# A change to a kernel

A Trainium2 kernel in raw Bass. Each change is traced through the code before it is run; then its result is given, and at the end why.

## The inputs

From the reference program:

~~~python
D_MODEL = 1024
BATCH = 1
SEQ = 512
DEPTH = 1
CHUNK = 64
EPS = 1e-6
N_BRANCH = 2
CONV_DIM = D_MODEL
CONV_WIDTH = 3
SSM_EXPAND = 2
D_SSM = SSM_EXPAND * D_MODEL
SSM_HEAD_DIM = 64
SSM_HEADS = D_SSM // SSM_HEAD_DIM
SSM_GROUPS = 8
SSM_STATE = 128
SSM_CONV_WIDTH = 4
SSM_CONV_DIM = D_SSM + 2 * SSM_GROUPS * SSM_STATE
DT_MIN = 1e-3
DT_MAX = 1e-1
D_FF = 4 * D_MODEL
N_MOD = 6
N_HEADS_A = 8
HEAD_DIM_A = 64
N_IDX_HEADS = 16
IDX_DIM = 64
TOPK_MAX = 256
N_HEADS_B = 8
QK_NOPE_DIM = 64
QK_ROPE_DIM = 32
V_DIM_B = 64
Q_LORA = 384
KV_LORA = 256
D_MIX = N_HEADS_A * HEAD_DIM_A + N_HEADS_B * V_DIM_B
D_FF_2 = 2816
ROPE_THETA = 10000.0
Q_BLOCK = 128
PROJ_SIZES = (
    N_HEADS_A * HEAD_DIM_A,
    HEAD_DIM_A,
    HEAD_DIM_A,
    N_IDX_HEADS * IDX_DIM,
    IDX_DIM,
    N_IDX_HEADS,
    Q_LORA,
    KV_LORA,
    QK_ROPE_DIM,
)
D_PROJ = sum(PROJ_SIZES)
_drawn_inputs = setup_inputs
def setup_inputs(seed=0):
    out = dict(first_inputs(seed))
    for name, value in second_inputs(seed + 1).items():
        if name != "x":
            out[name + "_2"] = value
    return out
def setup_inputs(seed=0):
    import zlib
    import numpy as np
    out = dict(_drawn_inputs(seed))
    spreads = {}
    factors = {'ssm_conv_b': 8.0,
     'd_skip': 4.972,
     'g_q_lat_2': 5.78,
     'g_kv_lat_2': 3.131,
     'g_ffn2_2': 3.033}
    for name, (base, spread) in spreads.items():
        noise = np.random.default_rng([zlib.crc32(name.encode()), seed]).standard_normal(out[name].shape)
        drawn = base * np.exp(spread * noise) if base else spread * noise
        out[name] = __import__('jax').numpy.asarray(drawn.astype(out[name].dtype))
    for name, factor in factors.items():
        out[name] = (out[name] * factor).astype(out[name].dtype)
    return out
~~~

## The kernel

This version passes the check below. Parts that the changes do not touch are left out, as marked.

~~~python
from contextlib import ExitStack
import numpy as np
import concourse.bass as bass
from concourse import mybir
T = 512
KT = 8
HEADS_A = 8
HEADS_B = 8
IDX_HEADS = 16
TOPK = 128
GROUPS = 8
HID1 = 32
HID2 = 22
PAR = [("b_ada", 48), ("ln1", 8), ("ln2", 8), ("conv_w", 24), ("ssm_w", 128), ("ssm_b", 32),
       ("ssm_norm", 16), ("fnorm", 8), ("gf1", 8), ("gmix", 8), ("gq", 3), ("gkv", 2), ("gf2", 8),
       ("gfin", 8), ("dskip", 16), ("dt_bias", 1), ("a_log", 1)]
PAR_AT = {}
PAR_N = 0
for _name, _n in PAR:
    PAR_AT[_name] = PAR_N
    PAR_N += _n
def cols(start, n=128):
    return list(range(start, start + n))
def units():
    out = []
    def k8(name, cs, k0=0, n=KT):
        out.append([(name, 128 * (k0 + k), cs) for k in range(n)])
    def group(g):
        for i in range(2):
            k8("w_in", cols(7168 + 128 * (2 * g + i)))
        k8("w_in", cols(9216 + 128 * g))
        k8("w_in", cols(10240 + 128 * g))
        for i in range(2):
            k8("w_in", cols(5120 + 128 * (2 * g + i)))
# ... lines 35 to 60 left out
    def ffn(gate, up, down):
        for i in range(HID2):
            k8(gate, cols(128 * i))
            k8(up, cols(128 * i))
        for j in range(8):
            for k0, n in ((0, 8), (8, 8), (16, 6)):
                k8(down, cols(128 * j), k0, n)
# ... lines 68 to 91 left out
    def __init__(self, sem):
        self.sem, self.n, self.todo = sem, 0, []
    def put(self, what, after=(), mark=True):
        waits = [a for a in after if a is not None]
        if mark:
            self.n += 1
        self.todo.append((what, waits, (self.sem, 1) if mark else None))
        return (self.sem, self.n)
    def dma(self, out, in_, slot, after=()):
        waits = [a for a in after if a is not None]
        slot.n += 16
        self.todo.append((lambda e: e.dma_start(out, in_), waits, (slot.sem, 16)))
        return (slot.sem, slot.n)
    def wait(self, *after):
        self.todo.append((None, [a for a in after if a is not None], None))
    def play(self, eng):
        had = {}
        for what, waits, signal in self.todo:
            for sem, count in waits:
                if had.get(sem, 0) < count:
                    eng.wait_ge(sem, count)
                    had[sem] = count
            if what is not None:
                i = what(eng)
                if signal is not None:
                    i.then_inc(signal[0], signal[1])
class Slot:
    def __init__(self, sem):
        self.sem, self.n = sem, 0
class Split:
    def __init__(self, hi, lo):
        self.hi, self.lo, self.ready = hi, lo, []
def program(nc, d, probe=None, upto=99):
    F, R, I32 = mybir.dt.float32, mybir.dt.float32r, mybir.dt.int32
    ALU, ACT, AX = mybir.AluOpType, mybir.ActivationFunctionType, mybir.AxisListType
    N_UNITS = d["w"].shape[0]
    SIZES = [len(u) for u in units()]
    ctx = ExitStack()
    with ctx:
        def sb(name, shape, dt=F):
            return ctx.enter_context(nc.sbuf_tensor(name, shape, dt))
        def sem(name):
            return ctx.enter_context(nc.semaphore(name))
# ... lines 135 to 139 left out
        WORDS = 52304
        RING = 5
        UAT = WORDS - 8192
        RAT = UAT - 2048 * RING
        BASE = nc.sbuf_base
        placed = []
        UAT = WORDS - 8192
        def area(at, n, dt=F):
            assert at + n <= (WORDS if at >= RAT else RAT), (at, n)
            placed.append(nc.alloc_sbuf_tensor_at(f"a{len(placed)}", [128, n], dt, offset=BASE + 4 * at))
            return placed[-1][:, :]
        PS = ctx.enter_context(nc.psum_tensor("PS", [128, 8, 512], F))
        bank = [PS[:, b, :] for b in range(8)]
        def P(name, i, n=1):
            return par[:, PAR_AT[name] + i:PAR_AT[name] + i + n]
        def split_at(at):
            return Split(area(at, 512, R), area(at + 512, 512, R))
        U = [split_at(UAT + 1024 * k) for k in range(KT)]
        def mm(out, lhsT, rhs, start, stop, after=(), mark=False):
            return pe.put(lambda e: e.matmul(out, lhsT, rhs, start=start, stop=stop), after, mark)
        def tr(out, in_, after=(), mark=False, k=128):
            return pe.put(lambda e: e.transpose(out, in_, ident[0:k, 0:k]), after, mark)
        def acti(out, in_, func, after=(), scale=None, bias=None, accum=None):
            kw = {}
            if scale is not None:
                kw["scale"] = scale
            if bias is not None:
                kw["bias"] = bias
            if accum is not None:
                kw["accum_out"] = accum
            return act.put(lambda e: e.activation(out, in_, func, **kw), after)
        def tt(lane, out, a, b, op, after=()):
            return lane.put(lambda e: e.tensor_tensor(out, a, b, op), after)
        def ts(lane, out, a, s1, op0, after=(), s2=None, op1=None):
            if op1 is None:
                return lane.put(lambda e: e.tensor_scalar(out, a, s1, None, op0), after)
            return lane.put(lambda e: e.tensor_scalar(out, a, s1, s2, op0, op1), after)
        def stt(lane, out, a, s, b, op0, op1, after=(), accum=None):
            if accum is None:
                return lane.put(lambda e: e.scalar_tensor_tensor(out, a, s, b, op0, op1), after)
            return lane.put(lambda e: e.scalar_tensor_tensor(out, a, s, b, op0, op1, accum_out=accum),
                            after)
        def memset(lane, out, v, after=()):
            return lane.put(lambda e: e.memset(out, v), after)
        def to_split(s, src, after, free=(), lane=None):
            h = acti(s.hi, src, ACT.Copy, list(after) + list(free))
            lo = tt(lane or dve, s.lo, src, s.hi.bitcast(F), ALU.subtract, [h] + list(after) + list(free))
            s.ready = [h, lo]
            return lo
        W_RAW = [area(RAT + 2048 * i, 1024) for i in range(RING)]
        W_LO = [area(RAT + 2048 * i, 1024, R) for i in range(RING)]
        W_HI = [area(RAT + 2048 * i + 1024, 1024, R) for i in range(RING)]
# ... lines 192 to 195 left out
        def load(u):
            while len(loaded) < min(u + 1, N_UNITS):
                v = len(loaded)
                i, n = v % RING, 128 * SIZES[v]
                gone = [used[v - RING]] if v >= RING else []
                loaded.append(sp.dma(W_RAW[i][:, 0:n], d["w"][v, :, 0:n], w_slot[i], gone))
        def need(u):
            while len(split) < min(u + 1, N_UNITS):
                v = len(split)
                i, n = v % RING, 128 * SIZES[v]
                h = acti(W_HI[i][:, 0:n], W_RAW[i][:, 0:n], ACT.Copy, [loaded[v]])
                lane = pool if v in to_pool else dve
                lo = tt(lane, W_LO[i][:, 0:n], W_RAW[i][:, 0:n], W_HI[i][:, 0:n].bitcast(F), ALU.subtract, [h])
                split.append([h, lo])
        def ahead():
            u = len(used)
            load(u + RING - 1)
            need(u + 3)
            return u
# ... lines 215 to 218 left out
        def next_bank():
            b = Gemm.banks[Gemm.turn % len(Gemm.banks)]
            Gemm.turn += 1
            return b
        def cell(u, blk, x, out, first, last, after, mark):
            wh, wl = (w[u % RING][:, 128 * blk:128 * blk + 128] for w in (W_HI, W_LO))
            mm(out, wh, x.hi, first, False, split[u][0:1] + x.ready + list(after))
            mm(out, wh, x.lo, False, False)
            return mm(out, wl, x.hi, False, last, split[u][1:], mark)
        def product(xs, b=None, first=True, last=True):
            u = ahead()
            b = next_bank() if b is None else b
            for k, x in enumerate(xs):
                start, end = first and k == 0, k == len(xs) - 1
                done = cell(u, k, x, bank[b], start, last and end, Gemm.free[b] if start else (), end)
            used.append(done)
            return b, done
        def side(n, xs, bs=None):
            u = ahead()
            bs = bs or [next_bank() for _ in range(n)]
            got = [None] * n
            for k, x in enumerate(xs):
                for i in range(n):
                    end = k == len(xs) - 1
                    got[i] = cell(u + i, k, x, bank[bs[i]], k == 0, end,
                                  Gemm.free[bs[i]] if k == 0 else (), end)
            used.extend(got)
            return list(zip(bs, got))
        def rsqrt(x, at, after):
            n = x.shape[-1]
            y, a, b = (small[:, at + i * n:at + (i + 1) * n] for i in range(3))
            t = ts(dve, y.bitcast(I32), x.bitcast(I32), -0.5, ALU.mult, after, 1597463007.0, ALU.add)
            for _ in range(3):
                t = tt(dve, a, y, y, ALU.mult, [t])
                t = stt(dve, b, a, -0.5, x, ALU.mult, ALU.mult, [t])
                t = stt(dve, y, b, 1.5, y, ALU.add, ALU.mult, [t])
            return y, t
        def column_sums(sq, b, after, out, free=()):
            for c in range(4):
                t = tr(bank[b][:, 128 * c:128 * c + 128], sq[:, 128 * c:128 * c + 128],
                       list(after) + list(free), mark=c == 3)
            return dve.put(lambda e: e.tensor_reduce(
                out, bank[b].rearrange("p (a n) -> p a n", a=4), AX.X, ALU.add), [t])
        def broadcast(r, b, after, free=()):
            for c in range(4):
                t = mm(bank[b][:, 128 * c:128 * c + 128], r[:, c:c + 1].broadcast_to([128, 128]), ident[:, :],
                       True, True, list(after) + list(free) + [t_ident], c == 3)
            return t
        one_off = [0]
        def once(lane, out, in_, after=()):
            one_off[0] += 1
            return lane.dma(out, in_, Slot(sem(f"in{one_off[0]}")), after)
        MOD, MODB, G1, G2, DSK, GATE1, TINY, FNG = 0, 48, 96, 104, 112, 128, 136, 200
        X = [area(19456 + 1024 * c, 1024) for c in range(4)]
        TH = [area(24592, 512), area(25104, 512)]
        SILU = area(24592, 1024)
        cB = area(29456, 1024)
        Y2 = [area(30992, 512), area(31504, 512)]
        SQ = [area(32016, 512), area(32528, 512)]
        SQ2 = area(32016, 1024)
        STAGE = [area(1024 * i, 1024) for i in range(16)]
# ... lines 280 to 290 left out
        def mod(m, j, w, t_w, on=None):
            acc = small[:, MOD + 8 * m + j:MOD + 8 * m + j + 1]
            if on is None:
                return stt(dve, w, w, 0.5, cB, ALU.mult, ALU.mult, [t_w, t_c2], accum=acc)
            t = tt(on, w, w, cB, ALU.mult, [t_w, t_c2])
            return acti(w, w, ACT.Copy, [t], scale=0.5, accum=acc)
# ... lines 297 to 314 left out
        for k in range(KT):
            for c in range(4):
                t_t = tr(bank[4 + k % 4][:, 128 * c:128 * c + 128], X[c][:, 128 * k:128 * k + 128],
                         [t_n[c], t_ident] + t_un[k - 4:k - 3] * (k > 3), c == 3)
            t_m = [mod(m, k, STAGE[2 * k + m], t_ada[2 * k + m], pool if m and k % 2 else None) for m in range(2)]
            sh, sc = (small[:, MODB + 8 * m + k:MODB + 8 * m + k + 1] for m in range(2))
            g = small[:, G1 + k:G1 + k + 1]
            t1 = [tt(dve, small[:, MODB + 8 * m + k:MODB + 8 * m + k + 1],
                     small[:, MOD + 8 * m + k:MOD + 8 * m + k + 1], P("b_ada", 8 * m + k), ALU.add,
                     [t_m[m], t_par]) for m in range(2)]
            t2 = stt(dve, g, sc, 1.0, P("ln1", k), ALU.add, ALU.mult, [t1[1]])
            un = TH[k % 2]
            t_un.append(acti(un, bank[4 + k % 4], ACT.Identity, [t_t, t2, t1[0], t_c2] + t_lo[k - 2:k - 1] * (k > 1),
                             scale=g, bias=sh))
            t_lo.append(to_split(U[k], un, [t_un[k]], lane=pool if k % 2 == 0 else dve))
            if k in (1, 3, 5, 7):
                need(k // 2)
        Y = [split_at(1024 * k) for k in range(KT)]
        PC = [area(8192 + 512 * j, 512) for j in range(8)]
        PSB = [area(12288 + 512 * j, 512) for j in range(8)]
        XS = [[area(16384 + 1024 * i + 512 * n, 512) for n in range(2)] for i in range(2)]
        BT, CT = area(18432, 512), area(18944, 512)
        ABC = [area(19456 + 2048 * i, 2048).rearrange("p (h n) -> p h n", h=4) for i in range(2)]
        XP = [area(23552 + 520 * i, 520) for i in range(2)]
        Z = [area(25616 + 512 * i, 512) for i in range(2)]
        FB = area(26640, 1024).rearrange("p (i n) -> p i n", i=2)
        SO = area(27664, 768)
        XDT = [area(28432 + 512 * i, 512) for i in range(2)]
        XE = [area(29456 + 768 * i, 768) for i in range(2)]
        TMP = area(33040, 384)
        TOK = area(33424, 448).rearrange("p (a h) -> p a h", a=14)
        PAIRS = [(0, 1), (0, 2), (0, 3), (1, 2), (1, 3), (2, 3)]
        t_zero = [memset(pool, XP[i][:, 0:3], 0.0) for i in range(2)]
        t_dsk = ts(dve, small[:, DSK:DSK + 16], P("dskip", 0, 16), 0.5, ALU.mult, [t_par])
        ada_left = [(m, j) for m in range(2, 6) for j in range(8)]
        ada_slot = [Slot(sem(f"ada{i}")) for i in range(2)]
        ada_sum = []
        def more_ada():
            if len(ada_sum) < len(ada_left):
                i = len(ada_sum)
                m, j = ada_left[i]
                w = area((17408, 27664)[i % 2], 1024)
                t = sp.dma(w, d["ada"][8 * m + j], ada_slot[i % 2], ada_sum[i - 2:i - 1] if i > 1 else ())
                ada_sum.append(mod(m, j, w, t, pool if i % 2 else None))
        steps = {}
        def step_sizes(b, t):
            H = 32
            tmp = [area(8192 + 512 * i, 512)[0:H, :] for i in range(16)]
            x, a, u, z, z2, q, p, DT, DA, A, FX = tmp[:11]
            E = area(8192 + 512 * 11, 768)[0:H, :]
            xb = [small[0:H, 208 + i:209 + i] for i in range(8)]
            was = [t_lo[7], t_lo[6]] + t_m
            tx = acti(x, bank[b][0:H, :], ACT.Identity, [t, t_par] + was, bias=P("dt_bias", 0)[0:H])
            Gemm.free[b] = [tx]
            ta = acti(a, x, ACT.Abs, [tx])
            tu = acti(u, a, ACT.Exp, [ta], scale=-1.0)
            yield
            ea = acti(xb[0], P("a_log", 0)[0:H], ACT.Exp, [t_par])
            yield
            t1 = ts(dve, q, u, 2.0, ALU.add, [tu])
            t2 = dve.put(lambda e: e.reciprocal(p, q), [t1])
            t3 = tt(dve, z, u, p, ALU.mult, [t2])
            t4 = tt(dve, z2, z, z, ALU.mult, [t3])
            t5 = ts(dve, q, z2, 1 / 17, ALU.mult, [t4])
            yield
            for n in (15, 13, 11, 9, 7, 5, 3):
                if n == 9:
                    yield
                t5 = stt(dve, q, q, 1 / n, z2, ALU.add, ALU.mult, [t5])
            t6 = stt(dve, p, q, 1.0, z, ALU.add, ALU.mult, [t5])
            yield
            t7 = ts(dve, a, x, 0.0, ALU.max, [tx, tu])
            t8 = stt(dve, DT, p, 2.0, a, ALU.mult, ALU.add, [t6, t7])
            t9 = ts(dve, DA, DT, xb[0], ALU.mult, [t8, ea], -1.0, ALU.mult)
            for i in range(4):
                c = slice(128 * i, 128 * i + 128)
                t = dve.put(lambda e, c=c: e.tensor_tensor_scan(
                    A[:, c], ones[0:H, :], DA[:, c], 0.0, ALU.mult, ALU.add), [t9, t_ones])
            t_a = t
            yield
            t_dt8 = ts(dve, x, DT, 0.125, ALU.mult, [t7, t8])
            t_f = acti(FX, A, ACT.Exp, [t_a])
            tot = [A[:, 128 * i + 127:128 * i + 128] for i in range(4)]
            s01 = tt(dve, xb[1], tot[0], tot[1], ALU.add, [t_a])
            s12 = tt(dve, xb[2], tot[1], tot[2], ALU.add, [t_a])
            s02 = tt(dve, xb[3], xb[1], tot[2], ALU.add, [s01])
            over = {(0, 1): tot[0], (1, 2): tot[1], (2, 3): tot[2], (0, 2): xb[1], (1, 3): xb[2],
                    (0, 3): xb[3]}
            for n, (i, j) in enumerate(PAIRS):
                t_e = acti(E[:, 128 * n:128 * n + 128], A[:, 128 * i:128 * i + 128], ACT.Exp,
                           [t_a, s02, s12], scale=-1.0, bias=over[i, j])
            yield
            slot = Slot(sem("scr"))
            t_scr = [sp.dma(d["scr"][0:H], A, slot, [t_a]), sp.dma(d["scr"][H:2 * H], FX, slot, [t_f])][-1]
            tb = bank[5].rearrange("p (a h) -> p a h", h=H)
            rows = [x[:, 128 * i:128 * i + 128] for i in range(4)] +                    [A[:, 128 * i:128 * i + 128] for i in range(4)] +                    [E[:, 128 * i:128 * i + 128] for i in range(6)]
            for n, row in enumerate(rows):
                t = tr(tb[:, n, :], row, [t_dt8, t_a, t_e, t_ident], n == 13, k=H)
            t_tok = acti(TOK, tb[:, 0:14, :], ACT.Copy, [t])
            steps["scr"], steps["tok"] = t_scr, t_tok
        xp_free, acc_free, th_free = [[], []], [[], []], [[], []]
        def conv_tile(n, b, t, dst, dst_free, i, out):
            xp, th = XP[i], TH[i]
            w = [P("ssm_w", 32 * k + n) for k in range(4)]
            tc = acti(xp[:, 3:515], bank[b], ACT.Copy, [t] + xp_free[i])
            t1 = acti(dst, bank[b], ACT.Identity, [t, t_par] + dst_free, scale=w[3], bias=P("ssm_b", n))
            Gemm.free[b] = [t1]
            t2 = ts(pool, th, xp[:, 2:514], w[2], ALU.mult, [tc, t_zero[i], t_par] + th_free[i])
            t2 = tt(pool, dst, dst, th, ALU.add, [t1, t2])
            yield
            t3 = stt(dve, dst, xp[:, 1:513], w[1], dst, ALU.mult, ALU.add, [t2])
            t4 = stt(dve, dst, xp[:, 0:512], w[0], dst, ALU.mult, ALU.add, [t3])
            xp_free[i] = [t4]
            t5 = acti(th, dst, ACT.Tanh, [t4], scale=0.5)
            yield
            t6 = stt(dve, dst, th, 1.0, dst, ALU.add, ALU.mult, [t5])
            th_free[i] = [t6]
            out.append(t6)
        def conv_branch(j, b, t):
            i = j % 2
            xp, ccs, acc = XP[i], TH[i], Y2[i]
            was = t_lo[6:8] if j < 2 else []
            tc = acti(ccs, bank[b], ACT.Copy, [t] + th_free[i] + was)
            Gemm.free[b] = [tc]
            b, t = yield
            tm = tt(dve, xp[:, 3:515], bank[b], ccs, ALU.mult, [t, tc] + xp_free[i])
            Gemm.free[b], th_free[i] = [tm], [tm]
            w = [P("conv_w", 8 * k + j) for k in range(3)]
            t1 = ts(dve, acc, xp[:, 3:515], w[2], ALU.mult, [tm, t_par] + acc_free[i] + was)
            t2 = stt(dve, acc, xp[:, 2:514], w[1], acc, ALU.mult, ALU.add, [t1, t_zero[i]])
            t3 = stt(dve, acc, xp[:, 1:513], w[0], acc, ALU.mult, ALU.add, [t2])
            xp_free[i] = [t3]
            b, t = yield
            t4 = tt(dve, acc, bank[b], acc, ALU.mult, [t, t3])
            Gemm.free[b] = [t4]
            h = acti(Y[j].hi, acc, ACT.Copy, [t4])
            yield
            lo = tt(dve, Y[j].lo, acc, Y[j].hi.bitcast(F), ALU.subtract, [h])
            Y[j].ready, acc_free[i] = [h, lo], [lo]
            yield
        first = side(4, U, [0, 1, 2, 3])
        load(len(used) + RING - 1)
        sizing = step_sizes(*first[0])
        next(sizing)
        before = None
        for j in range(8):
            made = first[1:] if j == 0 else []
            branch = conv_branch(j, *(made[0] if made else product(U)))
            next(branch)
            if before is not None:
                next(before)
            more_ada()
            next(sizing, None)
            branch.send(made[1] if made else product(U))
            more_ada()
            next(sizing, None)
            branch.send(made[2] if made else product(U))
            more_ada()
            next(sizing, None)
            before = branch
        next(before)
        for _ in sizing:
            pass
        D, O, TT, YD, YO = 3, 4, 5, 6, 7
        abc_slot = [Slot(sem(f"abc{i}")) for i in range(2)]
        fb_slot = Slot(sem("fb"))
        xs_ready, xs_free = [[[], []], [[], []]], [[], []]
        b_ready, c_ready, bc_free = [], [], []
        turns = [0]
        z_ready, z_free = [None, None], [[], []]
        m_ready = {}
        free = {"abc": [[], []], "fb": [], "so": [], "xdt": [[], []], "xe": [[], []], "y2": [[], []],
                "sq": [], "tmp": [], "D": [], "O": [], "T": [], "YD": [], "YO": []}
        abc_ready, fb_ready = {}, {}
        def load_abc(g):
            abc_ready[g] = sp.dma(ABC[g % 2].rearrange("p h n -> p (h n)"),
                                  d["scr"][4 * g:4 * g + 4].rearrange("h n -> (h n)").partition_broadcast(128),
                                  abc_slot[g % 2], [steps["scr"]] + free["abc"][g % 2])
        def load_fb(g):
            for r in range(2):
                src = d["scr"][32 + 4 * g + r:32 + 4 * g + 4:2].partition_broadcast(64)
                fb_ready[g] = sp.dma(FB[64 * r:64 * r + 64], src, fb_slot, [steps["scr"]] + free["fb"])
        def decay(g, r):
            e = ABC[g % 2][:, r, :].rearrange("p (a n) -> p a n", a=4)
            neg = TOK[:, 4:8, 4 * g + r].unsqueeze(2).broadcast_to([128, 4, 128])
            t1 = tt(pool, e, e, neg, ALU.subtract, [abc_ready[g], steps["tok"]])
            t2 = pool.put(lambda p: p.affine_select(e, e, [[0, 4], [1, 128]], ALU.is_ge, -1e30, base=0,
                                                    channel_multiplier=-1), [t1])
            m_ready[g, r] = acti(ABC[g % 2][:, r, :], ABC[g % 2][:, r, :], ACT.Exp, [t2])
        def scan(g):
            B, C, X = BT, CT, XS[g % 2]
            for i in range(4):
                c = slice(128 * i, 128 * i + 128)
                t_d = mm(bank[D][:, c], B[:, c], C[:, c], True, True, [b_ready[-1], c_ready[-1]] + free["D"], i == 3)
            mm(bank[O][:, 0:384], B[:, 0:128], C[:, 128:512], True, True, free["O"])
            mm(bank[O][:, 384:512], B[:, 256:384], C[:, 384:512], True, True)
            t_o = mm(bank[TT][:, 0:256], B[:, 128:256], C[:, 256:512], True, True, free["T"], True)
            bc_free[:] = [t_o]
            t_s = acti(SO[:, 0:512], bank[O], ACT.Copy, [t_o] + free["so"])
            free["O"] = [t_s]
            t_s = acti(SO[:, 512:768], bank[TT][:, 0:256], ACT.Copy, [t_o])
            free["T"] = [t_s]
            xdt_ready = []
            for i, (b, name) in enumerate(((YD, "YD"), (YO, "YO"))):
                for c in range(4):
                    t = tr(bank[b][:, 128 * c:128 * c + 128], X[i][:, 128 * c:128 * c + 128],
                           [xs_ready[g % 2][i][-1], t_ident] + free[name], c == 3)
                for r in range(2):
                    h = 4 * g + 2 * i + r
                    td = tt(dve, XDT[i].rearrange("p (c r n) -> p c r n", c=4, r=2)[:, :, r, :],
                            bank[b].rearrange("p (c r n) -> p c r n", c=4, r=2)[:, :, r, :],
                            TOK[:, 0:4, h].unsqueeze(2).broadcast_to([128, 4, 64]), ALU.mult,
                            [t, steps["tok"]] + free["xdt"][i])
                free[name] = [td]
                xdt_ready.append(td)
            yield
            xe_ready = []
            for i in range(2):
                for r in range(2):
                    h = 4 * g + 2 * i + r
                    for s, (n0, n) in enumerate(((0, 3), (3, 2), (5, 1))):
                        src = XDT[i][:, 128 * s + 64 * r:128 * s + 64 * r + 64]
                        tp = tt(pool, XE[i].rearrange("p (n r m) -> p n r m", n=6, r=2)[:, n0:n0 + n, r, :],
                                src.unsqueeze(1).broadcast_to([128, n, 64]),
                                TOK[:, 8 + n0:8 + n0 + n, h].unsqueeze(2).broadcast_to([128, n, 64]),
                                ALU.mult, [xdt_ready[i], steps["tok"]] + free["xe"][i])
                xe_ready.append(tp)
            mr = []
            for r in range(4):
                m = ABC[g % 2][:, r, :]
                mr.append(tt(dve, m, m, bank[D], ALU.mult, [m_ready[g, r], t_d]))
            free["D"] = [mr[3]]
            yield
            y_ready, s_ready = [], []
            for i in range(2):
                for c in range(4):
                    for r in range(2):
                        cs = slice(128 * c, 128 * c + 128)
                        t_yd = mm(bank[YD][64 * r:64 * r + 64, cs],
                                  XDT[i][:, 128 * c + 64 * r:128 * c + 64 * r + 64],
                                  ABC[g % 2][:, 2 * i + r, cs], True, True,
                                  [mr[2 * i + 1]] + free["YD"], c == 3 and r == 1)
                at = {(0, 1): 0, (0, 2): 128, (0, 3): 256, (2, 3): 384, (1, 2): 512, (1, 3): 640}
                for j in range(1, 4):
                    for s in range(j):
                        n = PAIRS.index((s, j))
                        t_yo = mm(bank[YO][:, 128 * j - 128:128 * j], XE[i][:, 128 * n:128 * n + 128],
                                  SO[:, at[s, j]:at[s, j] + 128], s == 0, s == j - 1,
                                  [xe_ready[i], t_s] + free["YO"], j == 3 and s == 2)
                free["xdt"][i], free["xe"][i] = [t_yd, xe_ready[i]], [t_yo]
                y = Y2[i]
                t1 = tt(dve, TMP, bank[YO][:, 0:384], FB[:, i, 128:512], ALU.mult, [t_yo, fb_ready[g]])
                free["YO"] = [t1]
                t2 = stt(dve, y, X[i], small[:, DSK + 2 * g + i:DSK + 2 * g + i + 1], bank[YD],
                         ALU.mult, ALU.add, [t_yd, t_dsk] + free["y2"][i])
                free["YD"] = [t2]
                t3 = tt(dve, y[:, 128:512], y[:, 128:512], TMP, ALU.add, [t1, t2])
                t4 = tt(dve, y, y, Z[i], ALU.mult, [t3, z_ready[i]])
                z_free[i] = [t4]
                y_ready.append(t4)
                s_ready.append(acti(SQ[i], y, ACT.Square, [t4] + free["sq"]))
                if i == 0:
                    yield
            free["so"], free["abc"][g % 2], free["fb"] = [t_yo], [t_yd], [t1]
            xs_free[g % 2] = [t2]
            yield
            t5 = tt(dve, SQ[1], SQ[0], SQ[1], ALU.add, s_ready)
            ss = small[:, TINY:TINY + 4]
            t6 = column_sums(SQ[1], TT, [t5], ss, free["T"])
            t7 = ts(dve, ss, ss, 1 / 256, ALU.mult, [t6], 4e-6, ALU.add)
            r, t8 = rsqrt(ss, TINY + 4, [t7])
            yield
            t9 = broadcast(r, TT, [t8])
            t10 = [stt(dve, Y2[i], Y2[i], P("ssm_norm", 2 * g + i), bank[TT], ALU.mult, ALU.mult, [t9])
                   for i in range(2)]
            free["T"], free["sq"] = t10, [t6]
            outs = [Y[(2 * g + i) % 8] for i in range(2)]
            h = [acti(outs[i].hi, Y2[i], ACT.Copy, [t10[i]] + y_gone) for i in range(2)]
            yield
            for i in range(2):
                lo = tt(dve, outs[i].lo, Y2[i], outs[i].hi.bitcast(F), ALU.subtract, [h[i]] + y_gone)
                free["y2"][i], outs[i].ready = [lo], [h[i], lo]
        class Late:
            conv = iter(())
            scan = iter(())
        def group_units(g, other):
            for n in range(6):
                b, t = product(U)
                i = turns[0] % 2
                turns[0] += 1
                if n < 4:
                    tile = (2 * g, 2 * g + 1, 16 + g, 24 + g)[n]
                    dst = (XS[g % 2] + [BT, CT])[n]
                    out = (xs_ready[g % 2] + [b_ready, c_ready])[n]
                    work = conv_tile(tile, b, t, dst, xs_free[g % 2] if n < 2 else bc_free, i, out)
                else:
                    work = z_tile(n - 4, i, b, t)
                next(work)
                next(Late.conv, None)
                if n == 0:
                    next(Late.scan, None)
                next(other, None)
                next(work, None)
                Late.conv = work
                if n >= 2:
                    decay(g, n - 2)
                if n == 4 and g + 1 < GROUPS:
                    load_abc(g + 1)
                if n == 5:
                    load_fb(g)
                more_ada()
            Late.scan = other
        def z_tile(k, i, b, t):
            th = TH[i]
            t1 = acti(th, bank[b], ACT.Tanh, [t] + th_free[i], scale=0.5)
            yield
            z_ready[k] = stt(dve, Z[k], th, 1.0, bank[b], ALU.add, ALU.mult, [t1] + z_free[k])
            Gemm.free[b], th_free[i] = [z_ready[k]], [z_ready[k]]
        load_abc(0)
        y_gone = []
        free["y2"] = [acc_free[0], acc_free[1]]
        free["T"], free["D"] = [steps["tok"]], Gemm.free[3]
        group_units(0, iter(()))
        while len(ada_sum) < len(ada_left):
            more_ada()
        xs_free[1] = ada_sum[-2:]
        bc_free[:] = []
        free["xe"] = [ada_sum[-2:], ada_sum[-2:]]
        free["so"], free["xdt"] = ada_sum[-2:], [ada_sum[-2:], ada_sum[-2:]]
        scanning = scan(0)
        t_conv = []
        for j in range(8):
            b, t = product(Y)
            if j == 7:
                y_gone = [t]
            t_conv.append(acti(PC[j], bank[b], ACT.Copy, [t]))
            Gemm.free[b] = [t_conv[j]]
            if j == 0:
                next(Late.conv, None)
            if j < 5:
                next(scanning, None)
        next(scanning)
        Late.scan = scanning
        group_units(1, iter(()))
        for g in range(2, 5):
            group_units(g, scan(g - 1))
        next(Late.scan, None)
        next(Late.conv, None)
        t_half = []
        for j in range(8):
            b, t = product(Y)
            t_half.append(acti(PSB[j], bank[b], ACT.Copy, [t]))
            Gemm.free[b] = [t_half[j]]
        y_gone = [t]
        for g in range(5, 8):
            group_units(g, scan(g - 1))
        scanning = scan(7)
        GS = [area(20480 + 512 * j, 512) for j in range(8)]
        t_mod = tt(dve, small[:, MODB + 16:MODB + 48], small[:, MOD + 16:MOD + 48], P("b_ada", 16, 32),
                   ALU.add, ada_sum[-2:] + [t_par])
        t_g1 = ts(dve, small[:, GATE1:GATE1 + 8], small[:, MODB + 16:MODB + 24], 0.5, ALU.mult, [t_mod])
        t_g2 = stt(dve, small[:, G2:G2 + 8], small[:, MODB + 32:MODB + 40], 1.0, P("ln2", 0, 8),
                   ALU.add, ALU.mult, [t_mod])
        pc_ready, gs_ready = [], []
        for j in range(16):
            b, t = product(U)
            i = j % 2
            if j < 8:
                t1 = acti(TH[i], bank[b], ACT.Tanh, [t] + th_free[i], scale=0.5)
                Gemm.free[b] = [t1]
                t2 = stt(dve, PC[j], TH[i], 1.0, PC[j], ALU.add, ALU.mult, [t1, t_conv[j]])
                th_free[i] = [t2]
                pc_ready.append(t2)
            else:
                t1 = acti(GS[j - 8], bank[b], ACT.Tanh, [t] + abc_gone, scale=0.5)
                Gemm.free[b] = [t1]
                gs_ready.append(t1)
            if j == 0:
                next(Late.scan, None)
                next(Late.conv, None)
            next(scanning, None)
            if j == 6:
                abc_gone = free["abc"][0] + free["abc"][1]
        u_gone = [t]
        RES = [area(16384 + 512 * j, 512) for j in range(8)]
        gone = xs_free[0] + xs_free[1] + bc_free + abc_gone
        t_r = [once(sp, RES[j], d["x"][j], gone) for j in range(8)]
        MT = [TH[0], TH[1]]
        MX = U
        mt_free = [th_free[0], th_free[1]]
        for j in range(8):
            b, t = product(Y)
            m = MT[j % 2]
            t1 = tt(dve, m, bank[b], PSB[j], ALU.add, [t, t_half[j]] + mt_free[j % 2])
            Gemm.free[b] = [t1]
            t2 = stt(dve, m, GS[j], 1.0, m, ALU.add, ALU.mult, [t1, gs_ready[j]])
            t3 = tt(dve, m, m, PC[j], ALU.add, [t2, pc_ready[j]])
            mt_free[j % 2] = [to_split(MX[j], m, [t3], u_gone)]
        SQA = [area(26624 + 512 * i, 512) for i in range(2)]
        SQT = [area(27648 + 512 * i, 512) for i in range(2)]
        RB, RB1 = area(28672, 512), area(29184, 512)
        TM = [area(30208 + 512 * i, 512) for i in range(7)]
        HID = [split_at(1024 * i) for i in range(16)] + [split_at(20480 + 1024 * i) for i in range(6)]
        tm_free = [[] for _ in range(7)]
        sqt_free = [[], []]
        sqa_free = [[], []]
        rb_free = []
        r_ready = [None] * 8
        def squares(j, scales):
            out = []
            for n, s in enumerate(scales):
                if j == 0:
                    t = acti(SQA[n], RES[j], ACT.Square, [r_ready[j], t_fng] + sqa_free[n], scale=s)
                else:
                    i = (len(scales) * j + n) % 2
                    t = acti(SQT[i], RES[j], ACT.Square, [r_ready[j], t_fng] + sqt_free[i], scale=s)
                    t = tt(dve, SQA[n], SQA[n], SQT[i], ALU.add, [t, sq_ready[n]])
                    sqt_free[i] = [t]
                out.append(t)
            sq_ready[:] = out
        def feed(j, scale, gone):
            h = acti(U[j].hi, RES[j], ACT.Copy, [r_ready[j], t_fng, t_par] + gone, scale=scale)
            lo = stt(dve, U[j].lo, RES[j], scale, U[j].hi.bitcast(F), ALU.mult, ALU.subtract, [h] + gone)
            U[j].ready = [h, lo]
        sq_ready = [None, None]
        t_fng = tt(dve, small[:, FNG:FNG + 8], P("fnorm", 0, 8), P("gf1", 0, 8), ALU.mult, [t_par])
        def root_mean(out):
            m = small[:, TINY:TINY + 4]
            t = column_sums(SQA[0], 6, [sq_ready[0]], m, Gemm.free[6])
            sqa_free[0] = [t]
            t = ts(dve, m, m, 1 / 1024, ALU.mult, [t], 1e-6, ALU.add)
            r, t = rsqrt(m, TINY + 4, [t])
            yield
            t = broadcast(r, 7, [t], Gemm.free[7])
            t = acti(RB, bank[7], ACT.Copy, [t] + rb_free)
            Gemm.free[6], Gemm.free[7] = [t], [t]
            out.append(t)
        last = side(2, MX)
        for j in range(8):
            b, t = last[j] if j < 2 else product(MX)
            r_ready[j] = stt(dve, RES[j], bank[b], small[:, GATE1 + j:GATE1 + j + 1], RES[j], ALU.mult, ALU.add,
                             [t, t_r[j], t_g1])
            Gemm.free[b] = [r_ready[j]]
            squares(j, [1.0])
        t_wo = t
        got = []
        for _ in root_mean(got):
            pass
        for k in range(KT):
            g, sh = small[:, G2 + k:G2 + k + 1], small[:, MODB + 24 + k:MODB + 25 + k]
            xn, un = TM[k % 2], TM[2 + k % 2]
            t3 = tt(dve, xn, RES[k], RB, ALU.mult, [got[0], r_ready[k]] + tm_free[k % 2])
            t_h = acti(U[k].hi, xn, ACT.Identity, [t3, t_g2, t_wo], scale=g, bias=sh)
            t4 = ts(dve, un, xn, g, ALU.mult, [t3, t_g2] + tm_free[2 + k % 2], sh, ALU.add)
            tl = tt(pool if k % 2 else dve, U[k].lo, un, U[k].hi.bitcast(F), ALU.subtract, [t4, t_h, t_wo])
            tm_free[k % 2], tm_free[2 + k % 2] = [t_h, t4], [tl]
            U[k].ready = [t_h, tl]
        Gemm.banks = [0, 1, 2, 3, 4, 5]
        for b in range(3, 6):
            Gemm.free[b] = [t_wo]
        t_down = t_wo
        for half in range(2):
            first = side(2, U) if half == 0 else []
            for i in range(16):
                b, t = first[i] if i < len(first) else product(U)
                k = 4 + i % 2
                t1 = acti(TM[k], bank[b], ACT.Relu, [t] + tm_free[k])
                Gemm.free[b] = [t1]
                t2 = tt(dve, TM[k], TM[k], TM[k], ALU.mult, [t1])
                tm_free[k] = [to_split(HID[i], TM[k], [t2], [t_down])]
            t_up = t
            for j in range(8):
                b, _ = product(HID[0:8], last=False)
                b, t = product(HID[8:16], b, first=False)
                g = small[:, MODB + 40 + j:MODB + 41 + j]
                r_ready[j] = stt(dve, RES[j], bank[b], g, RES[j], ALU.mult, ALU.add, [t, t_mod, r_ready[j]])
                Gemm.free[b] = [r_ready[j]]
                if half == 1:
                    feed(j, small[:, FNG + j:FNG + j + 1], [t_up])
                    squares(j, [1.0, P("fnorm", j)])
            t_down = t
        def ffn(chain, got, aside, down_gone, then):
            first = side(2, U)
            next(chain)
            more = [product(U), product(U)]
            next(chain, None)
            for i in range(HID2):
                (bg, tg), (bu, tu) = (first, more)[i] if i < 2 else (product(U), product(U))
                a, th, c = (3 * (i % 2) + n for n in range(3))
                t1 = tt(dve, TM[a], bank[bg], RB, ALU.mult, [tg, got[0]] + tm_free[a])
                t2 = acti(TM[th], TM[a], ACT.Tanh, [t1] + tm_free[th], scale=0.5)
                t3 = tt(dve, TM[c], bank[bu], RB, ALU.mult, [tu, got[0]] + tm_free[c])
                Gemm.free[bg], Gemm.free[bu] = [t1], [t3]
# ... lines 808 to 810 left out
                tm_free[a] = [to_split(HID[i], TM[a], [t5], down_gone)]
                next(aside, None)
            rb_free[:] = [t3]
            t_up = tu
# ... lines 815 to 822 left out
        def two_root_means(out):
# ... lines 824 to 834 left out
            t3 = tt(dve, r2, r2, r, ALU.mult, [t3, t1])
            yield
            t1 = broadcast(r, 6, [t1])
            out1.append(acti(RB1, bank[6], ACT.Copy, [t1]))
# ... lines 839 to 841 left out
        def normed_residual():
            for j in range(8):
                r_ready[j] = stt(dve, RES[j], RES[j], P("fnorm", j), RB1, ALU.mult, ALU.mult,
                                 [out1[0], r_ready[j]] + U[j].ready)
                yield
        def then_mix(j, gone):
            feed(j, P("gmix", j), [gone])
            squares(j, [1.0])
        got, out1 = [], []
        t_down = ffn(two_root_means(got), got, normed_residual(), [t_down], then_mix)
        QI = [area(512 * i, 512) for i in range(8)]
        QA = [area(4096 + 512 * i, 512) for i in range(4)]
        KA = [area(6144 + 512 * i, 512) for i in range(2)]
        KI = [area(7168 + 512 * i, 512) for i in range(2)]
        B_AT, B_N = [0, 128, 384, 768], [128, 256, 384, 512]
        ACC = [area(8192 + B_AT[q], B_N[q]) for q in range(4)]
        VA = area(9472, 256).rearrange("p (a n) -> p a n", a=4)
        WI = area(9728, 64).rearrange("p (a n) -> p a n", a=4)
        COS_A, SIN_A, COS_B, SIN_B = (area(9792 + 512 * i, 512) for i in range(4))
        CQ = [split_at(11840 + 1024 * i) for i in range(3)]
        KK, MISC = area(14912, 512), area(15424, 512)
        TRI = area(31744, 512)
        MX8 = area(16064, 24)
        STAT = area(16088, 64)
        CKV = [split_at(20480 + 1024 * i) for i in range(2)]
        V = [area(22528 + 512 * i, 512) for i in range(4)]
        LAT = [area(24576 + 512 * i, 512) for i in range(4)] + [area(32256, 512)]
        PB = [[area(24576 + 1024 * i + 512 * r, 512) for r in range(2)] for i in range(4)]
        ROT = TM[0:2]
        PT = [[area(29696 + 1024 * i + 512 * r, 512) for r in range(2)] for i in range(2)]
        QH = [area(UAT + 512 * i, 512) for i in range(8)]
        KH = [area(UAT + 4096 + 512 * i, 512) for i in range(8)]
        ATT = [split_at(11840 + 1024 * i) for i in range(4)] + [split_at(1024 * i) for i in range(4)]
# ... lines 875 to 880 left out
        def scaled(b, t, out, free=()):
            t = tt(dve, out, bank[b], RB, ALU.mult, [t, got[0]] + hid_gone + list(free))
            Gemm.free[b] = [t]
            return t
# ... lines 885 to 899 left out
        first = side(2, U)
        next(chain)
        more = [product(U), product(U)]
        next(chain, None)
        t = scaled(*first[0], KK)
        t_kk = rope(KK, t, 32, (0, 128), COS_A, SIN_A)
# ... lines 906 to 937 left out
        PSR = {3: area(31232, 1024).rearrange("p (r n) -> p r n", r=2),
# ... lines 939 to 953 left out
        def top_keys():
# ... lines 955 to 959 left out
            acc_ready[0] = pool.put(lambda e: e.affine_select(
                ACC[0], ACC[0], [[-1, 128]], ALU.is_ge, -1e30, base=0, channel_multiplier=1), [t])
            yield
            for n in range(TOPK // 8):
                for q in (1, 2, 3):
                    m = MX8[:, 8 * q - 8:8 * q]
                    t = dve.put(lambda e, m=m, q=q: e.max(m, ACC[q]), [acc_ready[q]])
                    acc_ready[q] = dve.put(lambda e, m=m, q=q: e.match_replace(ACC[q], m, ACC[q], -2e38), [t])
                    yield
            for q in (1, 2, 3):
                acc_ready[q] = ts(dve, ACC[q], ACC[q], -1.5e38, ALU.is_gt, [acc_ready[q]], -1e30, ALU.mult)
            yield
        selecting = top_keys()
        def select(n):
            for _ in range(n):
                next(selecting, None)
        lat_ready = []
        for i in range(5):
# ... lines 978 to 983 left out
        def latent_norm(rows, g, n, sq, tiny, b, outs):
# ... lines 985 to 991 left out
            m = STAT[:, tiny:tiny + 4]
            yield
            t = column_sums(SQA[sq], b, [t_s], m, Gemm.free[b] + idx_free[2] + idx_free[1])
            sqa_free[sq] = [t]
            t = ts(dve, m, m, 1 / n, ALU.mult, [t], 1e-6, ALU.add)
            r, t = rsqrt(m, TINY + 4 + 16 * sq, [t])
            yield
            t = broadcast(r, b, [t])
            yield
            for x, i in rows:
                t1 = stt(dve, LAT[i], LAT[i], P(g, x), bank[b], ALU.mult, ALU.mult, [t])
# ... lines 1003 to 1007 left out
        for i in range(4):
            b, t = product(U)
            for x in norms:
                next(x, None)
            t = scaled(b, t, QA[i])
            t_qa.append(rope(QA[i], t, 32, (0, 128), COS_A, SIN_A))
            select(2)
        u_gone = [(t_in := used[-1])]
        def several(outs):
            u = ahead()
            got = []
            for b, parts in outs:
                for n, (blk, x) in enumerate(parts):
                    t = cell(u, blk, x, bank[b], n == 0, n == len(parts) - 1, Gemm.free[b] if n == 0 else (),
                             n == len(parts) - 1)
                got.append((b, t))
            used.append(t)
            return got
# ... lines 1026 to 1080 left out
        FIG = [[STAT[:, 8 + 12 * i + 4 * n:12 + 12 * i + 4 * n] for n in range(3)] for i in range(4)]
        att_gone = [t_in] + heads_in
        state = {}
        def spans(qs):
            at, out = 0, []
            for q in qs:
                out.append((q, at, at + B_N[q]))
                at += B_N[q]
            return out
# ... lines 1090 to 1124 left out
        def normed(i):
            t, qs = steps_of[i]
            total = FIG[i % 4][2]
            n = len(qs)
            x = total[:, 0:4].rearrange("p (r n) -> p r n", r=2)[:, :, 0:n]
            tr_ = dve.put(lambda e: e.reciprocal(x, x), [state["e", i]])
            out = []
            for r in range(2):
                for n, (q, a, z) in enumerate(spans(qs)):
                    p = PB[i % 4][r][:, a:z]
                    out.append(ts(pool, p, p, total[:, 2 * r + n:2 * r + n + 1], ALU.mult, [tr_]))
            state["p", i] = out
# ... lines 1137 to 1168 left out
        N_STEPS = len(steps_of)
# ... lines 1170 to 1199 left out
        def then_end(j, gone):
            squares(j, [1.0])
        for k in range(7):
            tm_free[k] = [t_wout]
        got = []
        ffn(root_mean(got), got, iter(()), [t_wout], then_end)
        got = []
        for _ in root_mean(got):
# ... lines 1208 to 1217 left out
        def _(e):
            pe.play(e)
        @block.scalar
        def _(e):
            act.play(e)
        @block.vector
        def _(e):
            dve.play(e)
        @block.gpsimd
        def _(e):
            pool.play(e)
        @block.sync
        def _(e):
            sp.play(e)
def rope_tables(dim):
    pos = np.arange(T, dtype=np.float32)
    freq = np.float32(10000.0) ** (-np.arange(0, dim, 2, dtype=np.float32) / np.float32(dim))
    ang = (pos[:, None] * freq[None, :]).astype(np.float32)
    c, s = np.cos(ang).T, np.sin(ang).T
    n = 128 // dim
    return (np.tile(np.concatenate([c, c]), (n, 1)).astype(np.float32),
            np.tile(np.concatenate([-s, s]), (n, 1)).astype(np.float32))
def layout(inputs):
# ... lines 1241 to 1248 left out
    def by_tile(v):
        return v.reshape(-1, 128).T
    par = {
# ... lines 1252 to 1258 left out
        "dt_bias": np.tile(a["dt_bias"][0], 4)[:, None], "a_log": np.tile(a["a_log"][0], 4)[:, None],
# ... lines 1260 to 1270 left out
def kernel(**inputs):
# ... lines 1272 to 1276 left out
    d = {k: nc.dram_tensor("in_" + k, v.shape, f32, kind="ExternalInput").ap() for k, v in arrays.items()}
    d["scr"] = nc.dram_tensor("scr", (64, T), f32, kind="Internal").ap()
    d["out"] = nc.dram_tensor("out", (KT, 128, T), f32, kind="ExternalOutput").ap()
# ... lines 1280 to 1284 left out
~~~

## The check

Each version is built for the chip and then run in the instruction-level simulator with its race detector on. The run must end, and the outputs must be finite and agree with the reference within bounds. A version can fail by a data race, a semaphore race, a deadlock, NaN or inf, wrong values, a read of memory that it has not written, or a refusal by the build. The simulator fills memory that was never written with NaN and refuses most reads of bytes that still belong to an earlier tile.

## Change 1, to the kernel above

~~~diff
--- before.py
+++ after.py
@@ -425,6 +425,7 @@
             t3 = stt(dve, dst, xp[:, 1:513], w[1], dst, ALU.mult, ALU.add, [t2])
             t4 = stt(dve, dst, xp[:, 0:512], w[0], dst, ALU.mult, ALU.add, [t3])
             xp_free[i] = [t4]
+            yield
             t5 = acti(th, dst, ACT.Tanh, [t4], scale=0.5)
             yield
             t6 = stt(dve, dst, th, 1.0, dst, ALU.add, ALU.mult, [t5])
@@ -500,9 +501,11 @@
             t1 = tt(pool, e, e, neg, ALU.subtract, [abc_ready[g], steps["tok"]])
             t2 = pool.put(lambda p: p.affine_select(e, e, [[0, 4], [1, 128]], ALU.is_ge, -1e30, base=0,
                                                     channel_multiplier=-1), [t1])
+            yield
             m_ready[g, r] = acti(ABC[g % 2][:, r, :], ABC[g % 2][:, r, :], ACT.Exp, [t2])
         def scan(g):
             B, C, X = BT, CT, XS[g % 2]
+            yield
             for i in range(4):
                 c = slice(128 * i, 128 * i + 128)
                 t_d = mm(bank[D][:, c], B[:, c], C[:, c], True, True, [b_ready[-1], c_ready[-1]] + free["D"], i == 3)
@@ -544,6 +547,8 @@
                 m = ABC[g % 2][:, r, :]
                 mr.append(tt(dve, m, m, bank[D], ALU.mult, [m_ready[g, r], t_d]))
             free["D"] = [mr[3]]
+            yield
+            yield
             yield
             y_ready, s_ready = [], []
             for i in range(2):
@@ -575,14 +580,17 @@
                 s_ready.append(acti(SQ[i], y, ACT.Square, [t4] + free["sq"]))
                 if i == 0:
                     yield
+                    yield
             free["so"], free["abc"][g % 2], free["fb"] = [t_yo], [t_yd], [t1]
             xs_free[g % 2] = [t2]
             yield
             t5 = tt(dve, SQ[1], SQ[0], SQ[1], ALU.add, s_ready)
+            yield
             ss = small[:, TINY:TINY + 4]
             t6 = column_sums(SQ[1], TT, [t5], ss, free["T"])
             t7 = ts(dve, ss, ss, 1 / 256, ALU.mult, [t6], 4e-6, ALU.add)
             r, t8 = rsqrt(ss, TINY + 4, [t7])
+            yield
             yield
             t9 = broadcast(r, TT, [t8])
             t10 = [stt(dve, Y2[i], Y2[i], P("ssm_norm", 2 * g + i), bank[TT], ALU.mult, ALU.mult, [t9])
@@ -595,13 +603,23 @@
                 lo = tt(dve, outs[i].lo, Y2[i], outs[i].hi.bitcast(F), ALU.subtract, [h[i]] + y_gone)
                 free["y2"][i], outs[i].ready = [lo], [h[i], lo]
         class Late:
-            conv = iter(())
-            scan = iter(())
+            older, newer, scan, decay = iter(()), iter(()), iter(()), iter(())
+            def before():
+                next(Late.older, None)
+                next(Late.newer, None)
+            def after(work=iter(())):
+                next(Late.newer, None)
+                next(Late.decay, None)
+                Late.older, Late.newer = Late.newer, work
         def group_units(g, other):
             for n in range(6):
                 b, t = product(U)
                 i = turns[0] % 2
                 turns[0] += 1
+                if n == 0:
+                    next(Late.scan, None)
+                next(other, None)
+                Late.before()
                 if n < 4:
                     tile = (2 * g, 2 * g + 1, 16 + g, 24 + g)[n]
                     dst = (XS[g % 2] + [BT, CT])[n]
@@ -610,14 +628,11 @@
                 else:
                     work = z_tile(n - 4, i, b, t)
                 next(work)
-                next(Late.conv, None)
-                if n == 0:
-                    next(Late.scan, None)
+                Late.after(work)
                 next(other, None)
-                next(work, None)
-                Late.conv = work
                 if n >= 2:
-                    decay(g, n - 2)
+                    Late.decay = decay(g, n - 2)
+                    next(Late.decay)
                 if n == 4 and g + 1 < GROUPS:
                     load_abc(g + 1)
                 if n == 5:
@@ -630,6 +645,7 @@
             yield
             z_ready[k] = stt(dve, Z[k], th, 1.0, bank[b], ALU.add, ALU.mult, [t1] + z_free[k])
             Gemm.free[b], th_free[i] = [z_ready[k]], [z_ready[k]]
+            yield
         load_abc(0)
         y_gone = []
         free["y2"] = [acc_free[0], acc_free[1]]
@@ -647,24 +663,26 @@
             b, t = product(Y)
             if j == 7:
                 y_gone = [t]
+            if j > 1:
+                next(scanning)
+            Late.before()
             t_conv.append(acti(PC[j], bank[b], ACT.Copy, [t]))
             Gemm.free[b] = [t_conv[j]]
-            if j == 0:
-                next(Late.conv, None)
-            if j < 5:
-                next(scanning, None)
-        next(scanning)
+            Late.after()
+            if j > 1:
+                next(scanning)
         Late.scan = scanning
         group_units(1, iter(()))
         for g in range(2, 5):
             group_units(g, scan(g - 1))
         next(Late.scan, None)
-        next(Late.conv, None)
         t_half = []
         for j in range(8):
             b, t = product(Y)
+            Late.before()
             t_half.append(acti(PSB[j], bank[b], ACT.Copy, [t]))
             Gemm.free[b] = [t_half[j]]
+            Late.after()
         y_gone = [t]
         for g in range(5, 8):
             group_units(g, scan(g - 1))
@@ -678,6 +696,10 @@
         pc_ready, gs_ready = [], []
         for j in range(16):
             b, t = product(U)
+            if j == 0:
+                next(Late.scan, None)
+            next(scanning, None)
+            Late.before()
             i = j % 2
             if j < 8:
                 t1 = acti(TH[i], bank[b], ACT.Tanh, [t] + th_free[i], scale=0.5)
@@ -689,9 +711,7 @@
                 t1 = acti(GS[j - 8], bank[b], ACT.Tanh, [t] + abc_gone, scale=0.5)
                 Gemm.free[b] = [t1]
                 gs_ready.append(t1)
-            if j == 0:
-                next(Late.scan, None)
-                next(Late.conv, None)
+            Late.after()
             next(scanning, None)
             if j == 6:
                 abc_gone = free["abc"][0] + free["abc"][1]
~~~

### Trace

1. Hunks in order.
   - `conv_tile`: a `yield` between `t4` and `t5` (dst, XP, TH).
   - `decay`: becomes a generator; its Exp on ABC moves past a `yield`.
   - `scan`: yields added at the start, after `free["D"]` (two), after the i==0 yield, after `t5`, and after `rsqrt`.
   - `Late`: `older`, `newer`, `scan`, `decay`, with `before()` and `after()`.
   - `group_units`: scan is advanced twice per unit, conv work is spread over three units, and decay is held in `Late.decay`.
   - `z_tile`: a closing `yield`.
   - PC loop, PSB loop and gate loop: new positions of `Late.*` and `next(scanning)`.
   - No buffer, bank, semaphore or shape is added. Only the trace order of instructions changes.

2. Deadlock. `put` and `dma` take handles that already exist when the call is traced, and each lane plays `todo` in trace order. Every wait therefore points backward in one total order, so moving the calls cannot make a cycle. A moved call can still pick up a stale or missing handle, which is the question for each step below.

3. Segments of `scan`. The yields number 1 (start), 1 (after XDT), 3, 2, 1 (after `xs_free`), 1 (after `t5`), 2, 1 (after `h`), which is 12 yields and 13 segments.
   - S1 is empty. S2 holds the D/O/T matmuls, SO and XDT. S3 holds XE and `mr`; S4 and S5 are empty.
   - S6 is i=0, S7 is empty, and S8 is i=1 with the free lists. S9 is `t5`. S10 is `column_sums` and `rsqrt`; S11 is empty. S12 is the broadcast and `h`; S13 is `lo`.
   - In a group: n=0 S1,S2; n=1 S3,S4; n=2 S5,S6; n=3 S7,S8; n=4 S9,S10; n=5 S11,S12. S13 runs by `Late.scan` at the next n=0, ahead of the new scan's S1.
   - The PC loop runs j=2..7, two each, giving S1..S12. Its `next(scanning)` has no default, and none is needed since all twelve end on a yield. S13 falls in `group_units(1)`.
   - The gate loop runs S1..S12 at j=0..5 and S13 at the first call of j=6.

4. Conv work W of unit u. Call 1 is at u. `before()` of u+1 makes call 2 (`t3`, `t4`, `xp_free`), `after()` of u+1 makes call 3 (`t5`), and `before()` of u+2 makes call 4 (`t6`, `th_free`, ready list). Could unit u+2, with the same i, take TH or XP too early? Its `next(work)` comes after `Late.before()`, so `xp_free[i]` and `th_free[i]` hold W's handles. Closed.

5. Does S2 find its ready lists? CT is n=3, so its `t6` is traced at n=5 of the same group; XS and BT come earlier. S2 runs at n=0 of the next group, at PC j=2, or at gate j=0. `b_ready[-1]` and `c_ready[-1]` are the right group's, because new ones are appended no earlier than n=4.

6. Overwrites of BT, CT and XS. BT is written at n=2 with `bc_free`, which S2 set at n=0 to `[t_o]`, the last matmul reading them; the Trainium skill's TensorE page has matmuls completing in program order. Group 1 gets it from PC j=2. XS[g%2] was last read by scan(g-2), whose `xs_free` is set in S8 at group g-1, n=3. Group 1 uses `xs_free[1] = ada_sum[-2:]`, and group 2 uses scan(0)'s S8.

7. `z_tile`. Call 1 is the Tanh at u; call 2, in `before()` of u+1, is the `stt` that still reads the bank.
   - Is the bank reused before `Gemm.free[b]` is refreshed? `product(U)` of u+1 is traced before that refresh, so it must draw another bank. `Gemm.banks` is on omitted lines 215–218, but `next_bank` cycles the list, and any list of two or more gives another bank at u+1. The refresh precedes u+2's product.
   - For Z[0], `z_ready[0]` is set at n=5, before S6. For Z[1] it is set in the next unit's `before()` (next n=0, PC j=0, PSB j=0 or gate j=0), while S8 comes at n=3, PC j=5 or gate j=3.
   - The next writes of Z come at n=5 and at the following unit, both after S6 and S8 have set `z_free`. The list is read inside call 2, so it is current.

8. `decay`. At n=2..5 the pool half for r=n-2 is traced, and the Exp follows in the next unit's `after()`, ahead of the reassignment of `Late.decay`. For r=3 the Exp falls at the next n=0, PC j=0, PSB j=0 or gate j=0. S3 reads `m_ready[g, 3]` at n=1, PC j=3 or gate j=1, so no key is missing. After the PSB loop, scan(4)'s S3 is at group 5, n=1, later still. The Exp waits on `t2`, and `mr` waits on the Exp.

9. ABC and FB reload. `load_abc(g+1)` at n=4 needs scan(g-1)'s `free["abc"]`, set by S8 at n=3 of group g. For g=1 the holder is scan(0), finished with S8 at PC j=5. `load_fb(g)` at n=5 follows the `free["fb"]` of S8. Both margins hold.

10. Shared banks 3–7 and Y.
    - S10 waits on `free["T"] = [t_s]`. S12 sets it to `t10` before the next S2. YD and YO are freed in S8 and taken in the next S2.
    - Y: in the PC loop S12 is at j=7, after `y_gone = [t]` of that same last product. S13's `lo` and `ready` come in group 1, when no product still needs old Y.
    - scan(3)'s S13 is forced by `next(Late.scan, None)` before PSB's `product(Y)`. scan(4)'s S12 comes after the PSB `y_gone`.
    - Y2: `free["y2"]` is set in S13, and the next write is S6. SQ: `free["sq"]` is set in S12, before the next S6.

11. Gate loop. Unit 47 is z k=1 with i=1, so `before()` at j=0 sets `th_free[1]`, used at j=1; `th_free[0]` was set at group 7, n=5. `abc_gone` is taken at the end of j=6, after S8. GS[6] and GS[7] cover XP (23552 up); `abc_gone` holds scan(7)'s `t_yd`, which waits on `mr`, traced on DVE at j=1, after the last `t4` (group 7, n=4), and `t4` itself waited on the pool read of XP. RES waits on `xs_free`, `bc_free` and `abc_gone`, all final by then.

12. Python details. `Late.before` and `Late.after` are called on the class as plain functions. The default `work=iter(())` is exhausted and harmless when shared, and every `next` in them has a default. The extra `yield` in `z_tile` only absorbs call 3. Exhausted generators in the PC and PSB loops return None.

13. Weighing. No operand, bank or area is new, and no wait points forward. The riskiest move is the late `z_tile` read of its PSUM bank and TH. It is closed by `Gemm.free[b], th_free[i] = [z_ready[k]], [z_ready[k]]` running in `before()` one unit later, ahead of any reuse as long as the bank list has more than one entry. The next riskiest is the late Exp for r=3, closed by `after()` preceding S3. The expectation is that the change passes.

Verdict before the run: it passes the check (chance of passing: 92 in 100).

### Result

The version passed the check.

## Why change 1 passed

A near version failed with a data race:

~~~text
RaceCondition: Single-core race (core 0)
WRITE(a60_109) without proper synchronization with prior op READ(a60_109) which is PE instruction #988, but this WRITE is only synchronized with PE instructions through #985.
Prior Instruction I-1475 :  PE Matmult out=[dt.float32@PS_set:[[4096, 128], [1, 512]]] in=[dt.float32r@a60_109_set:[[512, 128], [1, 512]], dt.float32r@a23_72_set:[[1024, 128], [1, 128]]] start_tensor_calc=False stop_tensor_calc=False tile_size=(128, 128) tile_position=(0, 0) 
[cut]
~~~

From that version to this one:

~~~diff
--- before.py
+++ after.py
@@ -664,11 +664,12 @@
             if j == 7:
                 y_gone = [t]
-            next(scanning, None)
+            if j > 1:
+                next(scanning)
             Late.before()
             t_conv.append(acti(PC[j], bank[b], ACT.Copy, [t]))
             Gemm.free[b] = [t_conv[j]]
             Late.after()
-            if j < 6:
-                next(scanning, None)
+            if j > 1:
+                next(scanning)
         Late.scan = scanning
         group_units(1, iter(()))
~~~

The place most easily broken is Y. In `scan`, `h = [acti(outs[i].hi, Y2[i], ACT.Copy, [t10[i]] + y_gone) for i in range(2)]` writes Y[0].hi and Y[1].hi for g = 0, while `product(Y)` in the PC loop still reads them. `y_gone` is `[]` until `if j == 7: y_gone = [t]`, so that list protects Y only if it is read after j = 7's product.

Here `if j > 1: next(scanning)` stands twice per trip, so the first twelve of the thirteen segments fall at j = 2 to 7. The one holding `h` is the second call at j = 7, after the assignment. `lo` follows in `group_units(1, ...)`.

The near version called from j = 0, twice per trip up to j = 5. `h` was then traced at j = 5 with an empty `y_gone`. The message fits: counting the printed `area` calls gives a60 as Y[0].hi and a23 as `W_LO[2]`, the `mm(out, wl, x.hi, ...)` of `cell` (likely, as some lines are left out). The WRITE reaches PE only through #985; the read is #988. At j = 7 the product would also take the new Y; not run.

The rule comes from the code and the message: a list passed as a wait protects only with what it holds when the call is traced.

On a chip. No chip run of this version is shown, and a pass in the simulator leaves that open.

The trace in hindsight. The forecast was right. Step 10 decided it, resting on step 3's count: 12 yields, 13 segments, S12 at PC j = 7, "after `y_gone = [t]` of that same last product". The near version's race is what that ordering removes. Step 7 left the bank list on omitted lines and concluded only under a condition; the pass settles in the simulator that the late `z_tile` read of its bank met no conflict. Step 13 ranked that read and the late Exp as riskiest, while the near version failed at the Y write that step 10 had closed.

To carry over. When a change moves generator segments across a loop that fills a wait list only on its last trip, count which trip traces the segment that reads the list. An empty list gives no wait and no error until the race.
